# A change to a kernel

A Trainium2 kernel in Tile. Each change is traced through the code before it is run; then its result is given, and at the end why.

## The inputs

From the reference program:

~~~python
D_MODEL = 1024
BATCH = 1
SEQ = 256
DEPTH = 2
HEAD_DIM = 64
A_HEADS = 8
A_KV_HEADS = 2
B_GROUPS = ((128, 1), (512, 4), (2048, 16))
B_HEADS_PER_GROUP = 4
B_HEADS = len(B_GROUPS) * B_HEADS_PER_GROUP
GRID_W = 64
ROPE_THETA = 10000.0
Q_BLOCK = 128
N_EXPERTS = 16
N_GROUPS = 4
EXPERTS_PER_GROUP = N_EXPERTS // N_GROUPS
TOP_K = 2
D_EXPERT = 256
LN_EPS = 1e-5
RMS_EPS = 1e-6
DN_ALPHA = (2.0 * DEPTH) ** 0.25
DN_BETA = (8.0 * DEPTH) ** -0.25
A_Q = A_HEADS * HEAD_DIM
A_KV = A_KV_HEADS * HEAD_DIM
B_W = B_HEADS * HEAD_DIM
B_OUT = B_HEADS_PER_GROUP * HEAD_DIM
N_IN = A_Q + 2 * A_KV + 3 * B_W + 2 * D_MODEL
IN_SPLITS = (A_Q, A_Q + A_KV, A_Q + 2 * A_KV, A_Q + 2 * A_KV + B_W,
             A_Q + 2 * A_KV + 2 * B_W, A_Q + 2 * A_KV + 3 * B_W)
N_MEM = 256
N_BRANCH = 4
BRANCH_WIDTH = D_MODEL // N_BRANCH
IN_WIDTH = 9 * BRANCH_WIDTH
RET_HEADS = BRANCH_WIDTH // HEAD_DIM
RET_CHUNK = 128
POOL_WINDOWS = (2, 4, 8, 16)
POOL_GROUPS = len(POOL_WINDOWS)
def setup_inputs(seed=0):
    out = dict(first_inputs(seed))
    for name, value in second_inputs(seed + 1).items():
        if name != "x":
            out[name + "_2"] = value
    return out
def setup_inputs(seed=0):
    import zlib
    import numpy as np
    out = dict(_drawn_inputs(seed))
    spreads = {}
    factors = {'b_ada': 2.77,
     'q_norm_g': 8.0,
     'k_norm_g': 8.0,
     'norm_mem_g_2': 8.0,
     'ret_norm_g_2': 6.711,
     'pool_scale_2': 4.303,
     'na_q_norm_g_2': 8.0,
     'na_k_norm_g_2': 8.0,
     'na_rpb_2': 64.0,
     'mem_q_norm_g_2': 8.0,
     'mem_k_norm_g_2': 8.0,
     'norm_ffn_g_2': 2.978}
    for name, (base, spread) in spreads.items():
        noise = np.random.default_rng([zlib.crc32(name.encode()), seed]).standard_normal(out[name].shape)
        drawn = base * np.exp(spread * noise) if base else spread * noise
        out[name] = __import__('jax').numpy.asarray(drawn.astype(out[name].dtype))
    for name, factor in factors.items():
        out[name] = (out[name] * factor).astype(out[name].dtype)
    return out
~~~

## The kernel

This version passes the check below. Parts that the changes do not touch are left out, as marked.

~~~python
import math
from contextlib import ExitStack
import numpy as np
import concourse.bass as bass
import concourse.tile as tile
from concourse import mybir
F = mybir.dt.float32
R = mybir.dt.float32r
I32 = mybir.dt.int32
AF = mybir.ActivationFunctionType
OP = mybir.AluOpType
AX = mybir.AxisListType
DEPTH = 2
D = 1024
S = 256
# ... lines 16 to 19 left out
RMS_EPS = 1e-6
SLOPES = [2.0 ** (-8.0 * (h + 1) / 12) for h in range(12)]
TU = ((0, 2, 3, 6), (2, 3, 4, 6))
TJ = ((1, 2, 3), (2,))
NSB = (2, 2)
# ... lines 25 to 32 left out
NB8, NRAW, NHL, NT2, NZ1 = 9, 4, 6, 6, 4
# ... lines 34 to 40 left out
CV_MK = CV_MQ + 2
CV_N = CV_MK + 2
class Block:
    def __init__(self, net, src, nk):
        self.net, self.r, self.nk = net, net.raw(src), nk
        self.parts = [None, None]
    def hi(self, i):
        net = self.net
        h = net.wh.tile([128, 1024], R, name="whi", tag="whi")
        net.nc.scalar.copy(h, self.r[:, i * 1024:(i + 1) * 1024])
        self.parts[i] = h
    def lo(self, i, eng=None):
        net, h = self.net, self.parts[i]
        l = net.wl.tile([128, 1024], R, name="wlo", tag="wlo")
        (eng or net.nc.vector).tensor_sub(l, self.r[:, i * 1024:(i + 1) * 1024], h.bitcast(F))
        self.parts[i] = (h, l)
    def split(self, i):
        self.hi(i)
        self.lo(i)
    def __call__(self, k, cs):
        n = self.nk // 2
        nc_ = 2048 // self.nk
        h, l = self.parts[k // n]
        o = (k % n) * nc_
        sl = slice(o + cs.start, o + cs.stop)
        return h[:, sl], l[:, sl]
class Chain:
    def __init__(self, net, banks, lnr, xo, z, gain=None):
        self.net, self.nc, self.banks, self.lnr, self.xo, self.zo, self.gain = net, net.nc, banks, lnr, xo, z, gain
        self.sm = net.small([128, 4], "ln_sm", 4)
# ... lines 71 to 73 left out
        hs = slice(h * 512, (h + 1) * 512)
# ... lines 75 to 83 left out
        self.nc.scalar.activation(self.xo, self.u, AF.Square, bias=self.nmu, accum_out=self.q)
    def r1(self):
        self.rs = self.net.rstd(self.q, 1, LN_EPS, 1.0 / D)
# ... lines 87 to 99 left out
        self.rs = self.net.rstd(self.mv[:, 1:2], 1, LN_EPS)
    def s1b(self):
        for h in range(2):
            hs = slice(h * 512, (h + 1) * 512)
            self.nc.vector.scalar_tensor_tensor(self.u[:, hs], self.banks[h], self.mv[:, 0:1], self.lnr[:, 0, hs],
                                                op0=OP.subtract, op1=OP.mult)
    def s2(self):
        n = 1 if self.gain is None else 2
        for h in range(n):
            hs = slice(h * 512, D // n + h * 512)
            self.nc.vector.scalar_tensor_tensor(self.xo[:, hs], self.u[:, hs], self.rs, self.lnr[:, 1, hs],
                                                op0=OP.mult, op1=OP.add, accum_out=self.sm[:, 2 + h:3 + h])
    def sq2(self):
        nc = self.nc
        if self.gain is None:
            self.q = self.net.small([128, 1], "ln_q", 4)
            self.nmu = self.net.small([128, 1], "ln_nmu", 4)
            nc.vector.tensor_scalar_mul(self.nmu, self.sm[:, 2:3], -1.0 / D)
            nc.scalar.activation(self.zo, self.xo, AF.Square, bias=self.nmu, accum_out=self.q)
        else:
            self.q = self.net.small([128, 2], "ln_q2", 4)
            for h in range(2):
                hs = slice(h * 512, (h + 1) * 512)
                nc.scalar.activation(self.zo[:, hs], self.xo[:, hs], AF.Square, scale=1.0 / 32,
                                     accum_out=self.q[:, h:h + 1])
    def r2(self):
        if self.gain is None:
            self.rs = self.net.rstd(self.q, 1, LN_EPS, 1.0 / D)
        else:
            self.rs = self.net.rstd(self.q[:, 0:1], 1, RMS_EPS, self.q[:, 1:2], OP.add)
    def z(self):
        for h in range(2):
            hs = slice(h * 512, (h + 1) * 512)
            if self.gain is None:
                self.nc.vector.tensor_scalar(self.zo[:, hs], self.xo[:, hs], self.nmu, self.rs,
                                             op0=OP.add, op1=OP.mult)
            else:
                self.nc.vector.scalar_tensor_tensor(self.zo[:, hs], self.xo[:, hs], self.rs, self.gain[:, hs],
                                                    op0=OP.mult, op1=OP.mult)
class Net:
    def __init__(self, tc, a, out, ctx, dbg=None):
        self.tc, self.nc, self.a, self.out = tc, tc.nc, a, out
        self.dbg_hook = dbg
        self.ctx = ctx
        P = lambda name, bufs, **k: ctx.enter_context(tc.tile_pool(name=name, bufs=bufs, **k))
        self.const = P("const", 1)
        self.big = P("big", NB8)
        self.wr = P("wr", NRAW)
        self.wh = P("wh", NHL)
# ... lines 149 to 155 stand in the diff
        self.sm = P("sm", 1)
        self.ps = P("ps", 1, space=bass.MemoryType.PSUM)
    def b8(self, shape, dt=F, name="b8"):
        return self.big.tile(shape, dt, name=name, tag="b8")
    def t2(self, shape, dt=F, name="t2"):
        return self.sm.tile(shape, dt, name=name, tag="t2", bufs=NT2)
    def small(self, shape, name, bufs=2, dt=F):
        return self.sm.tile(shape, dt, name=name, tag=name, bufs=bufs)
    def acc(self, name="acc"):
        return self.ps.tile([128, 512], F, name=name, tag="acc", bufs=4)
    def tp(self, name="tp"):
        return self.ps.tile([128, 512], F, name=name, tag="tp", bufs=2)
    def sb(self, name="sb"):
        return self.ps.tile([128, 512], F, name=name, tag="sb", bufs=2)
# ... lines 170 to 172 left out
    def raw(self, src):
        r = self.wr.tile([128, 2048], F, name="wraw", tag="wraw")
        self.nc.sync.dma_start(r, src)
        return r
    def wblk(self, src, nk, pool=()):
        b = Block(self, src, nk)
        for i in range(2):
            b.hi(i)
            b.lo(i, self.nc.gpsimd if i in pool else None)
        self.tick()
        return b
    def tick(self):
        if self.bg and self.bg_on:
            self.bg.pop(0)()
    def fill(self, n=1):
        for _ in range(n):
            if self.fills:
                self.fills.pop(0)()
# ... lines 191 to 195 left out
    def mm3(self, ps, l, r, first, last):
        mm = self.nc.tensor.matmul
        mm(ps, l[0], r[0], start=first, stop=False)
        mm(ps, l[0], r[1], start=False, stop=False)
        mm(ps, l[1], r[0], start=False, stop=last)
    def rstd(self, var, n, eps, scale=1.0, op=OP.mult):
# ... lines 202 to 215 left out
    def head_rstd(self, x, nh):
        nc = self.nc
        sq = self.t2([128, 512], name="sq")
        ss = self.small([128, 16], "ssq", 3)
        nc.scalar.activation(sq[:, :nh * 64], x, AF.Square)
        nc.vector.tensor_reduce(ss[:, :nh], sq[:, :nh * 64].rearrange("p (h d) -> p h d", d=64),
                                axis=AX.X, op=OP.add)
        return self.rstd(ss[:, :nh], nh, RMS_EPS, 1.0 / 64)
    def fm_pair(self):
        return self.b8([128, 8, 256], R, name="fm_hi"), self.b8([128, 8, 256], R, name="fm_lo")
    def to_fm(self, z, t, fm, scale=None, shift=None):
        for b in range(2):
            self.fm_put(self.fm_tr(z, b), t, b, fm, scale, shift)
    def fm_tr(self, z, b, ps=None):
# ... lines 230 to 253 left out
        hi, lo = fm
        ts = slice(t * 128, (t + 1) * 128)
# ... lines 256 to 258 left out
    def proj_tm(self, x, specs, nk=8, by_block=False):
        ws = []
        for srcs, ncol in specs:
# ... lines 262 to 264 left out
        banks = []
        for _, ncol in specs:
# ... lines 267 to 288 left out
    def fm_bank(self, x, get, col0, nk, nfeat=2, ps=None):
        ps = ps or self.acc()
        for i in range(nfeat):
            cs = slice(col0 + i * 128, col0 + (i + 1) * 128)
            for k in range(nk):
                self.mm3(ps[:, i * 256:(i + 1) * 256], get(k, cs), (x[0][:, k], x[1][:, k]),
                         k == 0, k == nk - 1)
        return ps
    def exps(self, s, zz, n=2, w=256, inplace=False):
        nc = self.nc
        nm = self.small([128, 4], "sm_nm", 4)
        nc.vector.tensor_reduce(nm[:, :n], s, axis=AX.X, op=OP.max, negate=True)
        p = s if inplace else self.t2([128, n, w], name="prob")
        for i in range(n):
            nc.scalar.activation(p[:, i], s[:, i], AF.Exp, bias=nm[:, i:i + 1], accum_out=zz[i])
        return p
    def share(self, p, rz):
        for i in range(p.shape[1]):
            self.nc.vector.tensor_scalar_mul(p[:, i], p[:, i], rz[:, i:i + 1])
    def p_fm(self, p):
        q = self.tp()
        for t in range(2):
            for c in range(2):
                self.nc.tensor.transpose(q[:, c * 256 + t * 128:c * 256 + (t + 1) * 128],
                                         p[:, t, c * 128:(c + 1) * 128], self.ident)
        pt = self.t2([128, 2, 256], name="pt")
        self.nc.scalar.copy(pt, q.rearrange("p (c q) -> p c q", c=2))
        return pt
    def two_heads(self, o, pts, vs):
        n = len(pts[0])
        for c in range(n):
            for i in range(2):
                self.nc.tensor.matmul(o[i * 64:(i + 1) * 64], vs[i][c], pts[i][c], start=(c == 0), stop=(c == n - 1))
    def split_to(self, hi, lo, ps, scale=None):
        nc = self.nc
        if scale is None:
            nc.scalar.copy(hi, ps)
            nc.vector.tensor_sub(lo, ps, hi.bitcast(F))
        else:
            nc.scalar.activation(hi, ps, AF.Copy, scale=scale)
            nc.vector.scalar_tensor_tensor(lo, ps, scale, hi.bitcast(F), op0=OP.mult, op1=OP.subtract)
    def setup(self):
# ... lines 331 to 333 left out
        self.ident = C([128, 128], "ident")
        self.x = self.b8([128, 2, D], name="x")
        nc.sync.dma_start(self.cv, a["cv"])
        nc.gpsimd.dma_start(self.ident, a["k_ident"])
        self.iota = C([128, 128], "iota")
        self.tril = C([128, 128], "tril", R)
# ... lines 340 to 342 left out
        self.ones_r = C([128, 128], "ones", R)
        nc.vector.memset(self.ones_r.bitcast(F), 1.0)
        self.ones = self.ones_r.bitcast(F)
        self.mhalf = C([128, 16], "mhalf")
        nc.vector.memset(self.mhalf, -0.5)
        self.cond = C([128, 8], "cond")
        nc.scalar.activation(self.cond, self.cv[:, CV_C:CV_C + 8], AF.Silu)
        self.wrt = C([128, 8, NE], "wrt")
        nc.gpsimd.dma_start(self.wrt, self.rows(a["w_router"], 0, 8, 0, NE))
        self.rbias = C([128, NE], "rbias")
        nc.gpsimd.dma_start(self.rbias, bass.AP(tensor=a["router_bias"].tensor, offset=0,
                                                ap=[[0, 128], [1, NE]]))
    def ada_piece(self, l, pc, fin, row=False):
        nc = self.nc
        box = {}
        def load(k):
            if k == 0:
                box["acc"] = self.sm.tile([128, D], F, name="ada_acc", tag="s4b", bufs=2)
                if row:
                    nc.gpsimd.memset(box["acc"], 0.0)
                    nc.gpsimd.dma_start(box["acc"][0:1, :],
# ... lines 364 to 392 stand in the diff
        bc = CV_BADA + 48 * l + 8 * j + f0
        nc.vector.scalar_tensor_tensor(dst[:, f0:f0 + n], ps[:, :n], float(plus), self.cv[:, bc:bc + n],
                                       op0=OP.add, op1=OP.add)
    def ada_row(self, acc, scale):
# ... lines 397 to 403 stand in the diff
    def ada_mod1(self, l):
        self.mod1 = (self.small([128, 8], "sh1", 2), self.small([128, 8], "sc1", 2))
        sh, sc = self.mod1
        def fin(b, acc):
            self.ada_cols(l, acc, sh, 4 * b, 4, 0, 0, 0)
            self.ada_cols(l, acc, sc, 4 * b, 4, 512, 1, 1)
        return [self.ada_piece(l, b, lambda acc, b=b: fin(b, acc)) for b in range(2)]
    def bcast_row(self, dst, src, off, n):
        self.nc.gpsimd.dma_start(dst, bass.AP(tensor=src.tensor, offset=src.offset + off, ap=[[0, 128], [1, n]]))
    def flush(self, left=0):
        self.bg_on = True
        while len(self.bg) > left:
            self.tick()
        if not self.bg:
            self.settle()
    def block1(self, l):
# ... lines 420 to 425 left out
        nxt = self.ada_mod1(l + 1) if l + 1 < DEPTH else []
        self.bg += self.ada_piece(l, 3, lambda acc: self.ada_cols(l, acc, sh2, 0, 8, 0, 3, 0))
        self.bg += self.ada_piece(l, 4, lambda acc: self.ada_cols(l, acc, sc2, 0, 8, 0, 4, 1))
        self.bg += self.ada_piece(l, 2, lambda acc: m2.update(g1=self.ada_row(acc, 0.5)), True)
        self.bg += self.ada_piece(l, 5, lambda acc: m2.update(g2=self.ada_row(acc, 1.0)), True)
        for st in nxt:
            self.bg += st
        self.mixer(l, self.hT)
        mT = self.mem_fm(l)
        lnr = self.b8([128, 2, D], name="lnrow")
        self.bcast_row(lnr[:, 0], a["ln1_g"][l], 0, D)
        self.bcast_row(lnr[:, 1], a["ln1_b"][l], 0, D)
        assert len(self.bg) <= 24 + len(nxt) * 4 - 9
        self.router_mod(sc2, sh2)
        banks = self.tm_out(self.mrg, a["wo"][l], 8)
# ... lines 441 to 445 left out
        self.hT = self.hT2
        self.dbg(f"xf{l}", self.x)
    def tail(self, l, banks, lnr, x, mT, g1, sc2, sh2):
        nc, a = self.nc, self.a
        E = mybir.EngineType
# ... lines 451 to 453 left out
        with self.tc.manual_schedule(engines={E.DVE, E.Activation, E.PE}):
# ... lines 455 to 457 left out
            bk = []
            def mm(half, i, t):
                ts = slice(t * 128, (t + 1) * 128)
                for k in (2 * i, 2 * i + 1):
                    f = 4 * half + k
                    self.mm3(bk[t], (mT[0][:, f, ts], mT[1][:, f, ts]), mem[half](k, slice(0, 512)), f == 0, f == 7)
# ... lines 464 to 606 left out
        hT = self.hT2 = self.fm_pair()
# ... lines 608 to 646 left out
        E = mybir.EngineType
        with self.tc.manual_schedule(engines={E.DVE, E.Activation, E.PE}):
# ... lines 649 to 656 left out
            def load(b):
                for k in range(4):
                    r = self.wr.tile([128, 2048], F, name="wraw", tag="wraw")
                    for i in range(2):
                        nc.sync.dma_start(r[:, i * D:(i + 1) * D], a["ada"][0, b * 4 + k][:, i * D:(i + 1) * D])
                        raws[b].append(r[:, i * D:(i + 1) * D])
            def add(b, acc, f):
                if f == 0:
                    nc.vector.tensor_scalar_mul(acc, raws[b][0], self.cond[:, 0:1])
                else:
                    nc.vector.scalar_tensor_tensor(acc, raws[b][f], self.cond[:, f:f + 1], acc, op0=OP.mult, op1=OP.add)
# ... lines 668 to 768 left out
    def z1(self, t, name):
        return self.sm.tile([128, D], F, name=name, tag="z1", bufs=NZ1)
    def tm_out(self, x, srcs, nk):
        banks = [[self.acc() for _ in range(2)] for _ in range(2)]
        nb = nk // 2
        def go(t, b, get):
            ts = slice(t * 128, (t + 1) * 128)
# ... lines 776 to 781 left out
        for b in range(nb):
# ... lines 783 to 786 left out
            else:
                last.append((b, get))
# ... lines 789 to 791 left out
        return banks
    def rope_tables(self, l):
# ... lines 794 to 797 left out
        rope = self.t2([128, 2, 2, 64], name="rope")
        nc.gpsimd.dma_start(rope, a["k_rope"])
        rt = self.sm.tile([128, 2, 2, 2, 64], F, name="ropeg", tag="grow", bufs=2)
        for i in range(2):
            for t in range(2):
                nc.gpsimd.tensor_mul(rt[:, i, t, 0], rope[:, t, 0], gq[:, i])
                gv = gq[:, i].rearrange("p (d e) -> p d e", e=2)
                sv = rope[:, t, 1].rearrange("p (d e) -> p d e", e=2)
                ov = rt[:, i, t, 1].rearrange("p (d e) -> p d e", e=2)
                for e in range(2):
                    nc.gpsimd.tensor_mul(ov[:, :, e], sv[:, :, e], gv[:, :, 1 - e])
        self.rt = rt
    def mixer(self, l, hT):
        nc, a = self.nc, self.a
        w = a["win"][l]
        rt = self.rt
        self.bg_on = False
        if l == 0:
            qa, kva = self.qkv
        else:
            qa, kva = self.proj_tm(hT, [([self.pre[0], self.pre[1]], 512), ([self.pre[2]], 256)])
        u1, u2, u3 = [self.b8([128, 2048], name="dil") for _ in range(3)]
        qdT = u1[:, 0:1536].rearrange("p (c w) -> p c w", c=6)
        kdT = u2[:, 0:1536].rearrange("p (c w) -> p c w", c=6)
        vd0 = u3[:, 0:1024].rearrange("p (t w) -> p t w", t=2)
        vd1 = u1[:, 1536:2048].rearrange("p (t w) -> p t w", t=2)
        d2 = u2[:, 1536:2048].rearrange("p (t w) -> p t w", t=2)
# ... lines 825 to 881 stand in the diff
                    j = 2 * jj + i
# ... lines 883 to 983 stand in the diff
            for i in range(2):
                ps = self.fm_bank((oa[:, 0], oa[:, 1]), hl, i * 256, 4)
                fs = slice(4 * b + 2 * i, 4 * b + 2 * i + 2)
                nc.vector.scalar_tensor_tensor(mr[:, fs], gt[0][:, fs], 1.0, ps.rearrange("p (f w) -> p f w", f=2),
                                               op0=OP.add, op1=OP.mult)
        mh = self.b8([128, 8, 256], R, name="mrg_hi")
        ml = self.b8([128, 8, 256], R, name="mrg_lo")
        hl = self.wblk(a["wb"][l, 0], 2)
        for b in range(4):
            ps = self.fm_bank((ob[:, 0], ob[:, 1]), hl, b * 256, 2)
            fs = slice(2 * b, 2 * b + 2)
            m = self.t2([128, 2, 256], name="m2")
            nc.vector.scalar_tensor_tensor(m, gt[1][:, fs], 1.0, ps.rearrange("p (f w) -> p f w", f=2),
                                           op0=OP.add, op1=OP.mult)
            nc.vector.tensor_add(m, m, mr[:, fs])
            nc.scalar.copy(mh[:, fs], m)
            nc.vector.tensor_sub(ml[:, fs], m, mh[:, fs].bitcast(F))
        self.mrg = ((lambda f: mh[:, f]), (lambda f: ml[:, f]))
    def router_mod(self, sc2, sh2):
        nc = self.nc
        wr = self.wr2 = self.small([128, 8, NE], "wr2", 1)
        for f in range(8):
            nc.gpsimd.tensor_scalar_mul(wr[:, f], self.wrt[:, f], sc2[:, f:f + 1])
        ps = self.tp()
        for f in range(8):
            nc.tensor.matmul(ps[:, :NE], sh2[:, f:f + 1].to_broadcast([128, 128]), self.wrt[:, f],
# ... lines 1010 to 1012 left out
    def router_in(self, z, zT, t):
        for b in range(2):
            p = self.fm_tr(z[:, t], b)
            self.nc.scalar.copy(zT[:, 4 * b:4 * b + 4, t * 128:(t + 1) * 128], p.rearrange("p (f w) -> p f w", f=4))
# ... lines 1017 to 1020 left out
    def route(self, zT, gap):
        nc = self.nc
        ps = self.rps
        lg = self.small([128, 2, NE], "lg", 1)
        nc.vector.tensor_tensor(lg, ps[:, :2 * NE].rearrange("p (t e) -> p t e", t=2),
                                self.br[:, None, :].to_broadcast([128, 2, NE]), op=OP.add)
# ... lines 1027 to 1029 left out
        pk = self.sb()
        for _ in range(WA):
# ... lines 1032 to 1042 left out
        gs = self.small([128, 2, 4], "gs", 1)
# ... lines 1044 to 1047 left out
        nc.vector.tensor_reduce(gm, gs, axis=AX.X, op=OP.max)
# ... lines 1049 to 1051 left out
        nc.vector.tensor_reduce(gm, eq, axis=AX.X, op=OP.min)
        nc.vector.tensor_tensor(mem, eq, gm[:, :, None].to_broadcast([128, 2, 4]), op=OP.is_equal)
        ps = self.sb()
# ... lines 1055 to 1079 left out
        nc.vector.tensor_reduce(rk, gtt, axis=AX.X, op=OP.add)
# ... lines 1081 to 1093 left out
        self.ov = self.small([128, 1], "ov", 2, I32)
        nc.vector.tensor_scalar(self.ov, mx, 128.5, None, op0=OP.is_gt)
# ... lines 1096 to 1101 left out
        ps = self.tp("gu")
# ... lines 1103 to 1116 left out
        at = self.t2([128, 2, 2, 128], R, name="at")
# ... lines 1118 to 1127 left out
        z, xb, hh, hl, dT, cws = (st[k] for k in ("z", "xb", "hh", "hl", "dT", "cws"))
        pos, cw, ov = self.pos, self.cw, self.ov
# ... lines 1130 to 1134 left out
        banks, y, ys = None, None, {}
# ... lines 1136 to 1144 left out
        at = None
# ... lines 1146 to 1178 left out
        with self.tc.manual_schedule(engines={mybir.EngineType.DVE, mybir.EngineType.Activation}):
# ... lines 1180 to 1186 left out
        vs = []
# ... lines 1188 to 1200 left out
        mm = nc.tensor.matmul
# ... lines 1202 to 1212 left out
        pa, pt, y = self.tp(), self.tp(), [self.sb(), self.sb()]
# ... lines 1214 to 1255 left out
        row = self.small([128, D], "grow", 2)
# ... lines 1257 to 1261 left out
        ss = self.small([128, 1], "rms_ss", 3)
        nc.scalar.activation(z, x, AF.Square, accum_out=ss)
        rs = self.rstd(ss, 1, RMS_EPS, 1.0 / D)
        nc.vector.scalar_tensor_tensor(z, x, rs, grow, op0=OP.mult, op1=OP.mult)
# ... lines 1266 to 1299 left out
    def decay_log(self, l):
        nc = self.nc
        x = self.small([128, 8], "dec_x", 1)
        for i, nm in enumerate(("ret_decay_fwd_2", "ret_decay_bwd_2")):
            self.bcast_row(x[:, 4 * i:4 * i + 4], self.a[nm][l], 0, 4)
        u = self.small([128, 8], "dec_u", 1)
        s = self.small([128, 8], "dec_s", 1)
        q = self.small([128, 8], "dec_q", 1)
        p = self.small([128, 8], "dec_p", 1)
        nc.vector.scalar_tensor_tensor(u, x, -1.0, x, op0=OP.mult, op1=OP.min)
        nc.scalar.activation(u, u, AF.Exp)
        nc.vector.tensor_scalar_add(s, u, 2.0)
        nc.vector.reciprocal(s, s)
        nc.vector.tensor_mul(s, s, u)
        nc.vector.tensor_mul(q, s, s)
        nc.vector.memset(p, 2.0 / 17)
        for n in (15, 13, 11, 9, 7, 5, 3, 1):
            nc.vector.tensor_mul(p, p, q)
            nc.vector.tensor_scalar_add(p, p, 2.0 / n)
        nc.vector.tensor_mul(p, p, s)
        lg = self.dlog = self.small([128, 8], "dec_l", 2)
        nc.vector.scalar_tensor_tensor(lg, x, 0.0, p, op0=OP.min, op1=OP.subtract)
# ... lines 1322 to 1341 left out
        for i, (dst, gain) in enumerate(outs):
# ... lines 1343 to 1350 left out
        zz = self.small([128, 2, 8], "att_z", 2)
# ... lines 1352 to 1426 left out
        bk, banks = self.proj_tm(hT, [([p[0], p[1]], 512), ([p[2], w[3]], 512)])
# ... lines 1428 to 1460 left out
        bg, = self.proj_tm(hT, [([w[4]], 256)])
# ... lines 1462 to 1527 left out
        bk, bk2 = self.proj_tm(hT, [([w[5], w[6]], 512), ([w[7], w[8]], 512)])
# ... lines 1529 to 1545 left out
        banks = self.tm_out(((lambda f: mh[:, f]), (lambda f: ml[:, f])), a["wo2"][l], 8)
# ... lines 1547 to 1553 left out
        hT = self.fm_pair()
# ... lines 1555 to 1590 left out
        banks = self.tm_out(((lambda f: ah[f // 8][:, f % 8]), (lambda f: al[f // 8][:, f % 8])),
                            a["ffo"][l], 22)
# ... lines 1593 to 1603 left out
        self.ctx.enter_context(self.tc.manual_schedule(engines={mybir.EngineType.Pool, mybir.EngineType.SP}))
# ... lines 1605 to 1612 left out
        for blk in (self.block1, self.block2):
# ... lines 1614 to 1620 left out
    row, col = (p // 64).astype(f), (p % 64).astype(f)
# ... lines 1622 to 1624 left out
    cc = np.repeat(co, 2, -1)
    ss = np.stack([-si, si], -1).reshape(S, 64)
    tok = lambda t: np.ascontiguousarray(t.reshape(2, 128, *t.shape[1:]).swapaxes(0, 1), dtype=f)
    rope = tok(np.stack([cc, ss], 1))
# ... lines 1629 to 1637 left out
    dist = tok(np.stack(ds, 1))
# ... lines 1639 to 1643 left out
        lo, hi = np.clip(p - h, 0, S), np.clip(p + h, 0, S)
# ... lines 1645 to 1687 left out
        sc = [[(i * 512, i * 512 + 512), (D + i * 512, D + i * 512 + 512)] for i in range(2)]
# ... lines 1689 to 1728 left out
~~~

## The check

Each version is built for the chip and then run in the instruction-level simulator with its race detector on. The run must end, and the outputs must be finite and agree with the reference within bounds. A version can fail by a data race, a semaphore race, a deadlock, NaN or inf, wrong values, a read of memory that it has not written, or a refusal by the build. The simulator fills memory that was never written with NaN and refuses most reads of bytes that still belong to an earlier tile. Tile gives a tile its slot at its first write; tiles of one tag take their slots in the order in which the code first writes them, while other ready work may be reordered; a deadlock over slots is found when the kernel is built. The race detector takes semaphore waits and drains, with what follows from them, as order. Queue order serves between TensorE's matmuls and transposes, except in the row-tile case below; on another engine it does not order a compute instruction's write after an earlier compute instruction's read, whatever the distance. It also counts as data races, when nothing orders them, two engines on one PSUM bank and 32-partition quadrant, reads included; two matmuls from different row tiles of one tiling mode into one bank and quadrant; and two Pool instructions in which different Q7 cores both read or both write the same 16 partitions, the cores being counted from each operand's start partition. A wait on an engine's compute instruction covers its earlier compute instructions. Most reads of SBUF or PSUM bytes last written under another tensor's name are refused, padding included.

## Change 1, to the kernel above

~~~diff
--- before.py
+++ after.py
@@ -149,7 +149,9 @@
         self.wl = P("wl", NHL)
         self.bg = []
         self.fills = []
-        self.pend = None
+        self.pend = []
+        self.late = []
+        self.defer = False
         self.bg_on = True
         self.dr = P("dr", 1, space=bass.MemoryType.DRAM)
         self.mkv = {}
@@ -364,29 +366,38 @@
                                         bass.AP(tensor=self.a["b_ada"].tensor, offset=l * 6 * D + pc * D,
                                                 ap=[[D, 1], [1, D]]))
             return self.raw(self.a["ada"][l, pc * 4 + k])
-        def add(k, r):
+        def add(f, r):
             acc = box["acc"]
-            for i in range(2):
-                f = 2 * k + i
-                rv = r[:, i * D:(i + 1) * D]
-                if f == 0 and not row:
-                    nc.vector.tensor_scalar_mul(acc, rv, self.cond[:, 0:1])
-                else:
-                    nc.vector.scalar_tensor_tensor(acc, rv, self.cond[:, f:f + 1], acc, op0=OP.mult, op1=OP.add)
-            if k == 3:
-                fin(acc)
+            rv = r[:, f % 2 * D:(f % 2 + 1) * D]
+            if f == 0 and not row:
+                nc.vector.tensor_scalar_mul(acc, rv, self.cond[:, 0:1])
+            else:
+                nc.vector.scalar_tensor_tensor(acc, rv, self.cond[:, f:f + 1], acc, op0=OP.mult, op1=OP.add)
+            if f == 7:
+                self.late.append(lambda: fin(acc))
+                if not self.defer:
+                    self.sums()
         def go(k):
+            self.sums()
             r = load(k)
             self.settle()
-            self.pend = lambda: add(k, r)
+            self.pend = [lambda i=i: add(2 * k + i, r) for i in range(2)]
         return [lambda k=k: go(k) for k in range(4)]
     def settle(self):
-        if self.pend:
-            self.pend()
-            self.pend = None
+        while self.pend:
+            self.pend.pop(0)()
+    def sums(self):
+        while self.late:
+            self.late.pop(0)()
+    def tick2(self):
+        if not self.bg:
+            return [], []
+        old, self.pend = self.pend, []
+        self.bg.pop(0)()
+        return old[:1], old[1:]
     def ada_cols(self, l, acc, dst, f0, n, off, j, plus):
         nc = self.nc
-        ps = self.sb()
+        ps = self.acc() if self.defer else self.sb()
         for f in range(n):
             nc.tensor.matmul(ps[:, f:f + 1], acc[:, off + f * 128:off + (f + 1) * 128],
                              self.ones[:, 0:1], start=True, stop=True)
@@ -397,7 +408,7 @@
         nc = self.nc
         row = self.small([128, D], "grow", 2)
         for h in range(2):
-            ps = self.tp()
+            ps = self.acc() if self.defer else self.tp()
             nc.tensor.matmul(ps, self.ones, acc[:, h * 512:(h + 1) * 512], start=True, stop=True)
             nc.scalar.activation(row[:, h * 512:(h + 1) * 512], ps, AF.Copy, scale=float(scale))
         return row
@@ -825,57 +836,83 @@
         d01 = u3[:, 1024:2048].rearrange("p (t g w) -> p t g w", t=2, g=2)
         dist = [[d01[:, t, 0], d01[:, t, 1], d2[:, t]] for t in range(2)]
         gt = [self.b8([128, 8, 256], name="gate") for _ in range(2)]
-        def fm_job(i, dst, func, scale, ps=None):
-            hl = self.wblk(w[i], 8)
-            ps = self.fm_bank(hT, hl, 0, 8, ps=ps and ps())
-            nc.scalar.activation(dst, ps, func, scale=scale)
-        def vd_job(dst, n, srcs):
-            bk, = self.proj_tm(hT, [(srcs, n)])
-            for t in range(2):
-                nc.scalar.copy(dst[:, t], bk[t])
-        for dst, i0, sc in ((qdT, 3, 0.125), (kdT, 6, 1.0)):
-            for b in range(3):
-                self.fills.append(lambda i=i0 + b, d=dst[:, 2 * b:2 * b + 2], sc=sc:
-                                  fm_job(i, d, AF.Copy, sc, self.sb if i < 3 + NSB[l] else None))
-        self.fills.append(lambda: vd_job(vd0, 512, [w[9], w[10]]))
-        self.fills.append(lambda: vd_job(vd1, 256, [w[11]]))
-        self.fill(2)
         va = self.small([128, 2, 128], "va", 1)
+        oa = self.b8([128, 2, 4, 256], R, name="oa")
+        box = {}
+        def load(n):
+            if n < 17:
+                blk[n] = Block(self, w[3 + n], 4 if n in (6, 7) else 8)
+        def bank(n):
+            if n not in banks:
+                banks[n] = self.sb() if n < 2 else self.acc()
+            return banks[n]
+        def mm(n, i):
+            o, h = i // 2, i % 2
+            if n in (6, 7):
+                ts = slice(o * 128, (o + 1) * 128)
+                ps = bank(6 + o * 100)
+                for k in (2 * h, 2 * h + 1):
+                    f = 4 * (n - 6) + k
+                    self.mm3(ps, (hT[0][:, f, ts], hT[1][:, f, ts]), blk[n](k, slice(0, 512)), f == 0, f == 7)
+                return
+            ps = bank(n)[:, o * 256:(o + 1) * 256]
+            for k in range(4 * h, 4 * h + 4):
+                if n == 8:
+                    ts = slice(o * 128, (o + 1) * 128)
+                    self.mm3(ps, (hT[0][:, k, ts], hT[1][:, k, ts]), blk[n](k, slice(0, 256)), k == 0, k == 7)
+                else:
+                    self.mm3(ps, blk[n](k, slice(o * 128, (o + 1) * 128)), (hT[0][:, k], hT[1][:, k]), k == 0, k == 7)
+        def ev(n):
+            if n == 6:
+                return
+            if n == 7:
+                for t in range(2):
+                    nc.scalar.copy(vd0[:, t], banks[6 + t * 100])
+                return
+            if n < 6:
+                dst = (qdT, kdT)[n // 3][:, n % 3 * 2:n % 3 * 2 + 2]
+                nc.scalar.activation(dst, banks[n], AF.Copy, scale=0.125 if n < 3 else 1.0)
+            elif n == 8:
+                nc.scalar.copy(vd1, banks[n].rearrange("p (t w) -> p t w", t=2))
+            else:
+                b = (n - 9) % 4
+                nc.scalar.activation(gt[(n - 9) // 4][:, 2 * b:2 * b + 2], banks[n], AF.Tanh, scale=0.5)
+        blk, banks = {}, {}
+        def hi(n, i):
+            if n < 17:
+                blk[n].hi(i)
+        def lo(n, i):
+            if n < 17:
+                blk[n].lo(i)
+        def do(pieces):
+            for f in pieces:
+                f()
         qaT = self.sm.tile([128, 4, 256], F, name="qaT", tag="grow", bufs=2)
         kaT = self.sm.tile([128, 256], F, name="kaT", tag="kaT", bufs=1)
-        qrs = []
-        krs = []
-        for t in range(2):
-            nc.scalar.copy(va[:, t], kva[t][:, 128:256])
-            for which, src, nh in ((0, qa[t][:, :512], 8), (1, kva[t][:, :128], 2)):
-                rs = self.head_rstd(src, nh)
-                if which == 0:
-                    v = self.small([128, 16], "rs8", 2)
-                    nc.vector.tensor_scalar_mul(v[:, :nh], rs, 0.125)
-                    rs = v[:, :nh]
-                A = self.t2([128, nh, 64], name="ropeA")
-                B = self.t2([128, nh, 32, 2], name="ropeB")
-                s3 = src.rearrange("p (h d) -> p h d", d=64)
-                s4 = src.rearrange("p (h d e) -> p h d e", d=32, e=2)
-                cc = rt[:, which, t, 0][:, None, :].to_broadcast([128, nh, 64])
-                nc.vector.tensor_mul(A, s3, cc)
-                sv = rt[:, which, t, 1].rearrange("p (d e) -> p d e", e=2)
-                for e in range(2):
-                    nc.vector.tensor_mul(B[:, :, :, e], s4[:, :, :, 1 - e],
-                                         sv[:, None, :, e].to_broadcast([128, nh, 32]))
-                nc.vector.tensor_add(A, A, B.rearrange("p h d e -> p h (d e)"))
+        qrs, krs = [None] * 2, [None] * 2
+        def rope(t, which):
+            src, nh = ((qa[t][:, :512], 8), (kva[t][:, :128], 2))[which]
+            A = self.t2([128, nh, 64], name="ropeA")
+            B = self.t2([128, nh, 32, 2], name="ropeB")
+            s3 = src.rearrange("p (h d) -> p h d", d=64)
+            s4 = src.rearrange("p (h d e) -> p h d e", d=32, e=2)
+            nc.vector.tensor_mul(A, s3, rt[:, which, t, 0][:, None, :].to_broadcast([128, nh, 64]))
+            sv = rt[:, which, t, 1].rearrange("p (d e) -> p d e", e=2)
+            for e in range(2):
+                nc.vector.tensor_mul(B[:, :, :, e], s4[:, :, :, 1 - e],
+                                     sv[:, None, :, e].to_broadcast([128, nh, 32]))
+            B = B.rearrange("p h d e -> p h (d e)")
+            if which:
+                nc.vector.tensor_add(A, A, B)
+                krs[t] = A
+            else:
                 o = self.t2([128, 512], name="roped")
-                rb = rs[:, :, None].to_broadcast([128, nh, 64])
-                if which == 0:
-                    for s in range(2):
-                        ov = o.rearrange("p (j s d) -> p j s d", j=4, s=2)[:, :, s]
-                        nc.vector.tensor_mul(ov, A[:, s * 4:(s + 1) * 4],
-                                             rs[:, s * 4:(s + 1) * 4, None].to_broadcast([128, 4, 64]))
-                    qrs.append(o)
-                else:
-                    nc.vector.tensor_mul(o[:, :128].rearrange("p (h d) -> p h d", d=64), A, rb)
-                    krs.append(o)
-        for jj in range(2):
+                nc.vector.tensor_add(o.rearrange("p (j s d) -> p s j d", j=4, s=2),
+                                     A.rearrange("p (s j) d -> p s j d", s=2), B.rearrange("p (s j) d -> p s j d", s=2))
+                qrs[t] = o
+        def k_norm(t):
+            nc.vector.tensor_mul(krs[t], krs[t], rsk[t][:, :, None].to_broadcast([128, 2, 64]))
+        def q_tr(jj):
             p = self.tp()
             for i in range(2):
                 for t in range(2):
@@ -883,101 +920,260 @@
                     nc.tensor.transpose(p[:, i * 256 + t * 128:i * 256 + (t + 1) * 128],
                                         qrs[t][:, j * 128:(j + 1) * 128], self.ident)
             nc.scalar.copy(qaT[:, 2 * jj:2 * jj + 2], p)
-        p = self.tp()
-        for t in range(2):
-            nc.tensor.transpose(p[:, t * 128:(t + 1) * 128], krs[t][:, :128], self.ident)
-        nc.scalar.copy(kaT, p[:, :256])
-        oa = self.b8([128, 2, 4, 256], R, name="oa")
+        def k_tr():
+            p = self.tp()
+            for t in range(2):
+                nc.tensor.transpose(p[:, t * 128:(t + 1) * 128], krs[t].rearrange("p h d -> p (h d)"), self.ident)
+            nc.scalar.copy(kaT, p[:, :256])
         zz = self.small([128, 2, 8], "att_z", 2)
-        def scores(j):
-            pr = []
+        def S(j):
+            ss = box["s", j] = [self.sb() for _ in range(2)]
+            for t in range(2):
+                for h in range(2):
+                    hs = slice(h * 64, (h + 1) * 64)
+                    nc.tensor.matmul(ss[h][:, t * 256:(t + 1) * 256], qaT[hs, j, t * 128:(t + 1) * 128], kaT[hs, :],
+                                     start=True, stop=True)
+        def X(j):
+            pr = box["p", j] = []
             for h in range(2):
-                s = self.sb()
-                hs = slice(h * 64, (h + 1) * 64)
+                s3 = box["s", j][h].rearrange("p (n w) -> p n w", n=2)
+                n = 4 * h + j
+                nm = self.small([128, 4], "sm_nm", 4)
+                nc.vector.tensor_reduce(nm[:, :2], s3, axis=AX.X, op=OP.max, negate=True)
+                nc.vector.tensor_tensor(nm[:, :2], nm[:, :2], rsq[:, :, n], op=OP.mult)
+                p = self.t2([128, 2, 256], name="prob")
                 for t in range(2):
-                    nc.tensor.matmul(s[:, t * 256:(t + 1) * 256], qaT[hs, j, t * 128:(t + 1) * 128], kaT[hs, :],
-                                     start=True, stop=True)
-                n = 2 * j + h
-                pr.append(self.exps(s.rearrange("p (n w) -> p n w", n=2), [zz[:, t, n:n + 1] for t in range(2)]))
-            return pr
-        def values(j, pr):
+                    nc.scalar.activation(p[:, t], s3[:, t], AF.Exp, bias=nm[:, t:t + 1], scale=rsq[:, t, n:n + 1],
+                                         accum_out=zz[:, t, n:n + 1])
+                pr.append(p)
+        def N(j):
+            pr = box["p", j]
             rz = self.small([128, 2, 2], "att_rz", 2)
-            nc.vector.reciprocal(rz, zz[:, :, 2 * j:2 * j + 2])
-            pts = []
+            nc.vector.reciprocal(rz, zz[:, :, j:j + 5:4])
+            self.share(pr[0], rz[:, :, 0])
+            for t in range(2):
+                nc.scalar.activation(pr[1][:, t], pr[1][:, t], AF.Copy, scale=rz[:, t, 1:2])
+        def T(j):
+            pr = box["p", j]
             for h in range(2):
-                self.share(pr[h], rz[:, :, h])
-                pts.append(self.p_fm(pr[h]))
+                q = self.tp()
+                for c in range(2):
+                    for t in range(2):
+                        nc.tensor.transpose(q[:, c * 256 + t * 128:c * 256 + (t + 1) * 128],
+                                            pr[h][:, t, c * 128:(c + 1) * 128], self.ident)
+                nc.scalar.copy(pr[h], q.rearrange("p (c q) -> p c q", c=2))
+        def V(j):
             if j % 2 == 0:
-                bank["o"] = self.acc("oacc")
-            o = bank["o"][:, j % 2 * 256:(j % 2 + 1) * 256]
-            self.two_heads(o, [[pt[:, c] for c in range(2)] for pt in pts],
+                box["o"] = self.acc("oacc")
+            o = box["o"][:, j % 2 * 256:(j % 2 + 1) * 256]
+            self.two_heads(o, [[p[:, c] for c in range(2)] for p in box["p", j]],
                            [[va[:, c, h * 64:(h + 1) * 64] for c in range(2)] for h in range(2)])
             self.split_to(oa[:, 0, j], oa[:, 1, j], o)
-        bank = {}
+        zd = self.small([128, 2, 8], "att_z", 2)
+        def DS(u, gs):
+            jp, t = u // 2, u % 2
+            if gs[0] == 0:
+                box["d", u] = [self.sm.tile([128, 3, 256], F, name="sbias", tag="z1", bufs=NZ1) for _ in range(2)]
+            sb = box["d", u]
+            ss = [self.sb() for _ in range(2)]
+            for g in gs:
+                for i in range(2):
+                    hs = slice(i * 64, (i + 1) * 64)
+                    nc.tensor.matmul(ss[i][:, g % 2 * 256:(g % 2 + 1) * 256],
+                                     qdT[hs, 2 * g + jp, t * 128:(t + 1) * 128], kdT[hs, 2 * g + jp, :],
+                                     start=True, stop=True)
+            for g in gs:
+                for i in range(2):
+                    nc.vector.scalar_tensor_tensor(sb[i][:, g], dist[t][g], -SLOPES[4 * g + 2 * jp + i],
+                                                   ss[i][:, g % 2 * 256:(g % 2 + 1) * 256], op0=OP.mult, op1=OP.add)
+        def DX(u, i):
+            sv = box["d", u][i].rearrange("p g w -> p (g w)")[:, None, :]
+            z = zd[:, u % 2, 2 * (u // 2) + i:2 * (u // 2) + i + 1]
+            self.exps(sv, [z], 1, 768, True)
+        def DN(u):
+            c = 2 * (u // 2)
+            rz = self.small([128, 2], "att_rzd", 2)
+            nc.vector.reciprocal(rz, zd[:, u % 2, c:c + 2])
+            for i in range(2):
+                sv = box["d", u][i].rearrange("p g w -> p (g w)")
+                nc.scalar.activation(sv, sv, AF.Copy, scale=rz[:, i:i + 1])
+        def DT(u):
+            for g0, n in ((0, 2), (2, 1)):
+                for i in range(2):
+                    sb = box["d", u][i]
+                    p = self.tp()
+                    for g in range(g0, g0 + n):
+                        for c in range(2):
+                            nc.tensor.transpose(p[:, (2 * (g - g0) + c) * 128:(2 * (g - g0) + c + 1) * 128],
+                                                sb[:, g, c * 128:(c + 1) * 128], self.ident)
+                    nc.scalar.copy(sb[:, g0:g0 + n], p[:, :n * 256].rearrange("p (g w) -> p g w", g=n))
+        def DV(u):
+            jp, t = u // 2, u % 2
+            if u == 0:
+                box["od"] = self.acc("obacc")
+                box["ob"] = self.sm.tile([128, 2, 2, 256], R, name="ob", tag="s4b", bufs=2)
+            od, ob = box["od"], box["ob"]
+            vs = [[], []]
+            for i in range(2):
+                for g in range(3):
+                    h = 4 * g + 2 * jp + i
+                    vs[i] += [vd0[:, c, h * 64:(h + 1) * 64] if h < 8 else vd1[:, c, (h - 8) * 64:(h - 7) * 64]
+                              for c in range(2)]
+            self.two_heads(od[:, jp * 256 + t * 128:jp * 256 + (t + 1) * 128],
+                           [[pt[:, g, c * 128:(c + 1) * 128] for g in range(3) for c in range(2)]
+                            for pt in box["d", u]], vs)
+            if t:
+                self.split_to(ob[:, 0, jp], ob[:, 1, jp], od[:, jp * 256:(jp + 1) * 256])
+        E = mybir.EngineType
+        self.defer = True
+        with self.tc.manual_schedule(engines={E.DVE, E.Activation, E.PE}):
+            load(0)
+            load(1)
+            hi(0, 0)
+            lo(0, 0)
+            hi(0, 1)
+            for t in range(2):
+                nc.scalar.copy(va[:, t], kva[t][:, 128:256])
+            rsk = [self.head_rstd(kva[t][:, :128], 2) for t in range(2)]
+            lo(0, 1)
+            for t in range(2):
+                rope(t, 1)
+            for i in range(4):
+                mm(0, i)
+            ev(0)
+            load(2)
+            rope(0, 0)
+            hi(1, 0)
+            lo(1, 0)
+            for t in range(2):
+                k_norm(t)
+            rope(1, 0)
+            k_tr()
+            hi(1, 1)
+            lo(1, 1)
+            rsq = self.small([128, 2, 8], "rsq", 1)
+            for t in range(2):
+                sq = self.t2([128, 512], name="sq")
+                nc.scalar.activation(sq, qa[t][:, :512], AF.Square)
+                ss = self.small([128, 16], "ssq", 3)
+                nc.vector.tensor_reduce(ss[:, :8], sq.rearrange("p (h d) -> p h d", d=64), axis=AX.X, op=OP.add)
+                v = self.small([128, 16], "rs_v", 3)
+                nc.vector.tensor_scalar_add(v[:, :8], ss[:, :8], 64 * RMS_EPS)
+                nc.gpsimd.tensor_tensor(rsq[:, t], v[:, :8], self.mhalf[:, :8], op=OP.pow)
+            for i in range(2):
+                mm(1, i)
+            q_tr(0)
+            mm(1, 2)
+            q_tr(1)
+            mm(1, 3)
+            ev(1)
+            load(3)
+            hi(2, 0)
+            lo(2, 0)
+            hi(2, 1)
+            lo(2, 1)
+            S(0)
+            X(0)
+            for i in range(4):
+                mm(2, i)
+            ev(2)
+            hi(3, 0)
+            lo(3, 0)
+            N(0)
+            hi(3, 1)
+            lo(3, 1)
+            nc.gpsimd.dma_start(d01, a["k_dist"][:, :, 0:2])
+            nc.gpsimd.dma_start(d2, a["k_dist"][:, :, 2])
+            for j in range(4):
+                n = 3 + j
+                load(n + 1)
+                t0, t1 = self.tick2()
+                if j < 3:
+                    S(j + 1)
+                    hi(n + 1, 0)
+                    X(j + 1)
+                else:
+                    DS(0, (0, 1))
+                    hi(n + 1, 0)
+                T(j)
+                mm(n, 0)
+                lo(n + 1, 0)
+                do(t0)
+                hi(n + 1, 1)
+                V(j)
+                mm(n, 1)
+                if j < 3:
+                    N(j + 1)
+                else:
+                    DS(0, (2,))
+                    DX(0, 0)
+                    DX(0, 1)
+                lo(n + 1, 1)
+                do(t1)
+                for i in (2, 3):
+                    mm(n, i)
+                ev(n)
+            if l == DEPTH - 1:
+                self.decay_log(0)
+            DN(0)
+            for n in (7, 8):
+                load(n + 1)
+                t0, t1 = self.tick2()
+                hi(n + 1, 0)
+                lo(n + 1, 0)
+                for i in range(2):
+                    mm(n, i)
+                do(t0)
+                hi(n + 1, 1)
+                lo(n + 1, 1)
+                for i in (2, 3):
+                    mm(n, i)
+                do(t1)
+                ev(n)
+            for u in range(4):
+                n = 9 + 2 * u
+                load(n + 1)
+                t0, t1 = self.tick2()
+                if u < 3:
+                    DS(u + 1, (0, 1))
+                hi(n + 1, 0)
+                DT(u)
+                lo(n + 1, 0)
+                do(t0)
+                mm(n, 0)
+                mm(n, 1)
+                hi(n + 1, 1)
+                if u < 3:
+                    DS(u + 1, (2,))
+                DV(u)
+                lo(n + 1, 1)
+                if u < 3:
+                    DX(u + 1, 0)
+                    DX(u + 1, 1)
+                do(t1)
+                mm(n, 2)
+                mm(n, 3)
+                ev(n)
+                n += 1
+                load(n + 1)
+                t0, t1 = self.tick2()
+                hi(n + 1, 0)
+                lo(n + 1, 0)
+                mm(n, 0)
+                mm(n, 1)
+                if u < 3:
+                    DN(u + 1)
+                do(t0)
+                hi(n + 1, 1)
+                lo(n + 1, 1)
+                do(t1)
+                mm(n, 2)
+                mm(n, 3)
+                ev(n)
+            self.sums()
+        self.defer = False
         self.bg_on = True
-        for j in range(4):
-            pr = scores(j)
-            if j == 1:
-                nc.gpsimd.dma_start(d01, a["k_dist"][:, :, 0:2])
-                nc.gpsimd.dma_start(d2, a["k_dist"][:, :, 2])
-            if j in TJ[l]:
-                self.tick()
-            self.fill()
-            values(j, pr)
-        if l == DEPTH - 1:
-            self.decay_log(0)
-        self.fill(len(self.fills))
-        for i in range(2):
-            for b in range(4):
-                self.fills.append(lambda i=i, b=b: fm_job(12 + 4 * i + b, gt[i][:, 2 * b:2 * b + 2], AF.Tanh, 0.5))
-        ob = self.sm.tile([128, 2, 2, 256], R, name="ob", tag="s4b", bufs=2)
-        zz = self.small([128, 2, 8], "att_z", 2)
-        od = self.acc("obacc")
-        for jp in range(2):
-            for t in range(2):
-                sb = [self.sm.tile([128, 3, 256], F, name="sbias", tag="z1", bufs=NZ1) for _ in range(2)]
-                for gs in ((0, 1), (2,)):
-                    ss = [self.sb() for _ in range(2)]
-                    for g in gs:
-                        for i in range(2):
-                            hs = slice(i * 64, (i + 1) * 64)
-                            nc.tensor.matmul(ss[i][:, g % 2 * 256:(g % 2 + 1) * 256],
-                                             qdT[hs, 2 * g + jp, t * 128:(t + 1) * 128], kdT[hs, 2 * g + jp, :],
-                                             start=True, stop=True)
-                    for g in gs:
-                        for i in range(2):
-                            nc.vector.scalar_tensor_tensor(sb[i][:, g], dist[t][g], -SLOPES[4 * g + 2 * jp + i],
-                                                           ss[i][:, g % 2 * 256:(g % 2 + 1) * 256],
-                                                           op0=OP.mult, op1=OP.add)
-                rz = self.small([128, 2], "att_rz", 2)
-                pts = []
-                for i in range(2):
-                    sv = sb[i].rearrange("p g w -> p (g w)")[:, None, :]
-                    self.exps(sv, [zz[:, t, 2 * jp + i:2 * jp + i + 1]], 1, 768, True)
-                    if 2 * (2 * jp + t) + i in TU[l]:
-                        self.tick()
-                    self.fill()
-                    nc.vector.reciprocal(rz[:, i:i + 1], zz[:, t, 2 * jp + i:2 * jp + i + 1])
-                    self.share(sv, rz[:, i:i + 1])
-                for i in range(2):
-                    pt = self.sm.tile([128, 3, 256], F, name="ptd", tag="z1", bufs=NZ1)
-                    for g0, n in ((0, 2), (2, 1)):
-                        p = self.tp()
-                        for g in range(g0, g0 + n):
-                            for c in range(2):
-                                nc.tensor.transpose(p[:, (2 * (g - g0) + c) * 128:(2 * (g - g0) + c + 1) * 128],
-                                                    sb[i][:, g, c * 128:(c + 1) * 128], self.ident)
-                        nc.scalar.copy(pt[:, g0:g0 + n], p[:, :n * 256].rearrange("p (g w) -> p g w", g=n))
-                    pts.append(pt)
-                vs = [[], []]
-                for i in range(2):
-                    for g in range(3):
-                        h = 4 * g + 2 * jp + i
-                        vs[i] += [vd0[:, c, h * 64:(h + 1) * 64] if h < 8 else vd1[:, c, (h - 8) * 64:(h - 7) * 64]
-                                  for c in range(2)]
-                self.two_heads(od[:, jp * 256 + t * 128:jp * 256 + (t + 1) * 128],
-                               [[pt[:, g, c * 128:(c + 1) * 128] for g in range(3) for c in range(2)] for pt in pts], vs)
-            self.split_to(ob[:, 0, jp], ob[:, 1, jp], od[:, jp * 256:(jp + 1) * 256])
+        ob = box["ob"]
         mr = self.b8([128, 8, 256], name="mr")
         for b in range(2):
             hl = self.wblk(a["wa"][l, b], 4)
~~~

### Trace

1. Hunks, in order.
 - `Net.__init__`: `pend` becomes a list; `late` and `defer` are new.
 - `ada_piece`: one feature per `add`; `fin` goes to `late`; `go` runs `sums()` first. Touches the "s4b" tag (accumulators) and "wraw".
 - `settle`, `sums`, `tick2`: `tick2` pops one background piece and hands back the previous piece's two adds.
 - `ada_cols`, `ada_row`: PSUM from "acc" while `defer` holds.
 - `mixer`: hand-ordered body under `manual_schedule` for DVE, Activation and PE. Touches "sb" (2), "tp" (2), "acc" (4), "t2" (6), "z1" (4), "wh"/"wl" (6), "wraw" (4), "grow" (2), "s4b" (2), "att_z" (2).

2. Does deferred normalisation of q keep the numbers? `v = ss + 64 * RMS_EPS`, raised to `self.mhalf` = -0.5, gives (64(mean + eps))^-0.5, which is the old rstd times 0.125. `X` multiplies the negated maximum by `rsq[:, :, n]` and passes `scale=rsq[:, t, n:n+1]`. The factor is positive, so the maximum stays the maximum. Head index: `o` in layout (j s d) takes head 4s + j from `A`, and `n = 4 * h + j` names the same head. `zz[:, :, j:j + 5:4]` takes columns j and j+4, for j = 3 columns 3 and 7. The values agree.

3. Weight blocks: n = 0 to 16 map to `w[3]` to `w[19]`; n = 6, 7 use nk = 4 with 512 columns, and `f = 4 * (n - 6) + k` runs 0 to 7. Accumulation: `mm(n, 0)` and `mm(n, 1)` finish columns 0:256 before `mm(n, 2)` sends its start flag. The Trainium skill's PSUM page says a first matmul clears the written bits of the whole bank over its quadrants; the first half is complete by then, so nothing is lost. For n = 6 the two token tiles have banks of their own.

4. PSUM slots. "acc": `qa` and `kva` hold four; their last reads (`rope`, and the square of `qa[1]`) precede `mm(2, 0)`, the first use of `acc` in the block. Later, at j = 3, the live tiles are bank 6, bank 106 and `oacc`: three. In the u loop they are `obacc`, one bank and one from `sums`: three. "sb": banks 0 and 1 are evacuated before `S(0)`; each pair from `S` is read by `X` before the next. Row tiles: h = 0 writes `ss[0]`, h = 1 writes `ss[1]`, different banks. No shortage here.

5. "t2" in the opening: two squares go; `krs[0]` and `krs[1]` stay; `rope(0, 0)` adds A, B, o; `rope(1, 0)` then has krs×2, o0, A, B, o1 = 6 live, with the earlier A and B done on DVE. Six fit. `prob`: two for j and two for j+1, four. "z1": `DS(1)` takes slots three and four, `DS(2)` follows `DV(0)`, which frees the first two. "wh": blocks n and n+1 need four of six. "wraw": at j = 1 w5, a0, a1 and at most w4, which is four. All fit.

6. "s4b" has two slots, shared by `ada_acc` and `ob`. Which tiles are live when `ob` is first written? In `block1` the pieces are queued as 3, 4, 2 (row), 5 (row), then `nxt`, directly before `self.mixer`. The lines before are left out; leftovers in `bg` would shift the count, but `self.mod1` for a layer comes from those very pieces, and layer 0 has none earlier in the printed lines, so an empty queue is the natural reading.
 Calls of `tick2`, in order:
 - j = 0, 1, 2, 3: piece 3, k = 0..3.
 - n = 7, 8: piece 4, k = 0, 1.
 - u = 0, first and second half: piece 4, k = 2, 3.
 - u = 1, first half: piece 2, k = 0.
 - u = 1, second half: piece 2, k = 1.
 The adds returned by a tick belong to the piece before it. Piece 3's f = 6, 7 run at n = 7, and its `fin` runs in `sums()` at n = 8. Piece 4's accumulator is first written at n = 8, with the other slot to spare.

7. The first half of u = 1 (n = 11), in code order:
 - `tick2` runs `go(0)` of piece 2. It is a row piece, so `load(0)` issues `nc.gpsimd.memset(box["acc"], 0.0)`: a first write, taking the slot piece 3 left. Both slots are now held: piece 4's and piece 2's accumulators.
 - `do(t0)` runs piece 4's f = 6 on DVE.
 - `DV(1)`: t = 1, so `self.split_to(ob[:, 0, jp], ob[:, 1, jp], ...)` runs. This is the first write of `ob`: `nc.scalar.copy(hi, ps)` on Activation. The `tile` call in `DV(0)` gave it no slot.
 - `do(t1)` runs piece 4's f = 7 on DVE, after `DV(1)`.
 - Second half: `go` calls `self.sums()`, which runs piece 4's `fin`, the matmuls of `ada_cols` that read `acc`.

8. Can `ob` obtain a slot? Piece 2's accumulator is read until its own `fin`, at u = 3, second half. Piece 4's is freed only after `fin` at u = 1, second half. So the Activation copy waits for `ada_cols`. Those matmuls read `acc` after f = 7 is added on DVE. DVE is in manual order, and before f = 7 stands `nc.vector.tensor_sub(lo, ps, hi.bitcast(F))` of the same `split_to`, which reads `hi`, the output of the blocked copy. The cycle closes: copy, slot, `fin`, add f = 7, `tensor_sub`, copy.

9. Could order relax it? First writes of one tag follow code order, so the memset precedes `ob`; Pool is also in manual order by the `enter_context` line. DVE and Activation are listed in the block's `manual_schedule`, so f = 7 cannot pass `tensor_sub`. In the removed code `ob` competed with fewer ticks, placed by `TJ` and `TU`. Layer 1 queues 3, 4, 2, 5 identically, so it would meet the same cycle.

10. Remaining places. "grow": `rt` and `qaT` are finished (`rope`, `S(3)`) before `ada_row` at u = 3 wants a row. "att_z": `zz` and `zd` fill two slots, as needed. In `T`, the copy back into `pr[h]` follows the transposes that read it, a dependency Tile tracks. Tags inside `rstd` are in left-out lines.

11. Weighing: the arithmetic, PSUM and other pools close; "s4b" does not. Three tiles (piece 4's accumulator, piece 2's accumulator, `ob`) need two slots at `DV(1)`, and the release lies behind the blocked instruction in manual order on every schedule. The forecast is a deadlock over slots, found when the kernel is built; the remaining doubt is the unseen state of `bg` at entry.

Verdict before the run: it deadlocks (chance of passing: 6 in 100).

### Result

The version deadlocked.

~~~text
DeadlockException: Deadlock detected!
Tile wraw_1597 (needed by I-1598, InstDMACopy from kernel.py::177) is waiting for a slot of tag 'wraw' (without tag= or offset=, a tile's tag is its name) of pool 'wr' (bufs=4); all of that tag's slots are held by wraw_1394, wraw_1460, wraw_1465, wraw_1585.
Tile ob_1345 (needed by I-1549, InstTensorCopy from kernel.py::327) is waiting for a slot of tag 's4b' of pool 'sm' (bufs=2); all of that tag's slots are held by ada_acc_1157, ada_acc_1462.
If the tiles on a line above must be live at the same time, raise bufs= for their tag or give some of them another tag.
  line 1921, in kernel: with tile.TileContext(nc) as tc, ExitStack() as ctx:
~~~

## Trying a fix

Step 8 found it: `ada_acc_1157` is piece 4's accumulator, `ada_acc_1462` piece 2's, and `ob_1345` waits at I-1549. The `wraw_1597` line follows from the same stall. `ob` must be written before piece 2's memset; splitting each half in `DV` achieves that without another slot.

~~~diff
--- before.py
+++ after.py
@@ -1023,6 +1023,6 @@
                            [[pt[:, g, c * 128:(c + 1) * 128] for g in range(3) for c in range(2)]
                             for pt in box["d", u]], vs)
-            if t:
-                self.split_to(ob[:, 0, jp], ob[:, 1, jp], od[:, jp * 256:(jp + 1) * 256])
+            ts = slice(t * 128, (t + 1) * 128)
+            self.split_to(ob[:, 0, jp, ts], ob[:, 1, jp, ts], od[:, jp * 256 + t * 128:jp * 256 + (t + 1) * 128])
         E = mybir.EngineType
         self.defer = True
~~~

`ob` is first written in `DV(0)`, in the slot freed by piece 3's `fin` at n = 8. Piece 2's memset then waits for piece 4's `fin`, and piece 5's for piece 2's; neither `fin` needs the waiting Pool work. The slot count stays two. The halves of `od` are complete when read, and bank order is tracked. The main risk is a later fault that the build never reached, in left-out code or in the race check. Chance of passing: 77 in 100.

The patched version passed the check.

The pass bears out that an earlier first write of `ob` ends the deadlock. It was not run on a chip. The patch cures the fault: two slots suffice. In exchange the memsets of pieces 2 and 5 wait for the previous piece's `fin`, and `split_to` runs once per half. In the cause, "`ob` must be written before piece 2's memset" is too strong: the message itself offers larger `bufs=` or another tag.

## Why change 1 failed

The deciding rule, which the check's text states and step 9 uses, is that a tile gets its slot at its first write, in code order within a tag. A slot returns only after its tile's last access, here by a reader. Here that reader, `ada_cols` on TensorE, needs the add of f = 7, which stands in DVE's manual order behind a `tensor_sub` that reads the waiting copy's output. In the removed code the printed ticks before `ob`'s first write left one accumulator live, so a slot was free.

On a chip. The build stops while the instructions are being ordered, so no program exists and nothing reaches a chip.

The trace in hindsight. Steps 6 to 8 decided it: the tick count, the two live accumulators and the DVE order. Step 9 is false in "`ob` competed with fewer ticks, placed by `TJ` and `TU`": `wblk` ticked too. Before `ob`'s first write, layer 0 had 3 + 4 ticks in the j loop and 3 + 4 in the first two trips over jp and t, 14 printed (11 in layer 1), against 9 in the failing version; ticks in the left-out `proj_tm` lines are uncounted. Step 6 guessed an empty `bg` at entry; the order `ada_acc_1157`, `ob_1345`, `ada_acc_1462` fits that. Step 4 counts one bank from `sums` in the u loop, but `ada_row` takes two at u = 3; with `obacc` and one more bank that is four at most, which still fit. The failing build does not show whether layer 1 would meet the same cycle; the patched version passed with both layers.

To carry over. When background work is interleaved into a manually ordered block, list every tile of each shared tag at each first write, and check whether the instruction that frees a slot, or any instruction it depends on, stands in manual order behind, or needs the result of, the one that waits for the slot.
